# A change to a kernel

A Trainium2 kernel in Tile. Each change is traced through the code before it is run; then its result is given, and at the end why.

## The inputs

From the reference program:

~~~python
D_MODEL = 1024
BATCH = 1
SEQ = 256
DEPTH = 1
CHUNK = 64
EPS = 1e-6
RWKV_HEAD = 64
RWKV_HEADS = 8
RWKV_WIDTH = RWKV_HEADS * RWKV_HEAD
DECAY_LORA = 64
ICLR_LORA = 64
GATE_LORA = 128
GN_EPS = 64e-5
MLSTM_HEADS = 4
MLSTM_DK = 64
MLSTM_DV = 128
MLSTM_QK = MLSTM_HEADS * MLSTM_DK
MLSTM_WIDTH = MLSTM_HEADS * MLSTM_DV
CONV_WIDTH = 4
GATE_SOFTCAP = 15.0
MIX_WIDTH = RWKV_WIDTH + MLSTM_WIDTH
RWKV_COLS = 3 * RWKV_WIDTH + DECAY_LORA + ICLR_LORA + GATE_LORA
MLSTM_COLS = 2 * MLSTM_QK + 2 * MLSTM_WIDTH + 2 * MLSTM_HEADS
IN_COLS = RWKV_COLS + MLSTM_COLS
N_GROUPS = 4
EXPERTS_PER_GROUP = 8
N_EXPERTS = N_GROUPS * EXPERTS_PER_GROUP
TOP_K = 2
D_EXPERT = 256
DEPTH_2 = 2
N_EVEN = (DEPTH_2 + 1) // 2
N_ODD = DEPTH_2 // 2
GLA_HEADS = 4
GLA_DK = 64
GLA_DV = 128
GLA_RANK = 16
GLA_TAU = 16.0
GLA_CHUNK = 64
GLA_QK = GLA_HEADS * GLA_DK
GLA_V = GLA_HEADS * GLA_DV
SWA_HEADS = 8
SWA_KV_HEADS = 2
SWA_HEAD_DIM = 64
SWA_GROUP = SWA_HEADS // SWA_KV_HEADS
WINDOW = 128
def setup_inputs(seed=0):
    out = dict(first_inputs(seed))
    for name, value in second_inputs(seed + 1).items():
        if name != "x":
            out[name + "_2"] = value
    return out
def setup_inputs(seed=0):
    import zlib
    import numpy as np
    out = dict(_drawn_inputs(seed))
    spreads = {}
    factors = {'ada_b': 4.535,
     'mix_norm_w': 8.0,
     'rwkv_w_up': 25.304,
     'rwkv_k_k': 200.0,
     'rwkv_k_a': 4.478,
     'rwkv_gn_w': 64.0,
     'rwkv_gn_b': 200.0,
     'mlstm_conv_b': 200.0,
     'mlstm_i_b': 64.0,
     'mlstm_hn_w': 64.0,
     'ffn_norm_w': 34.528,
     'moe_b_group': 64.0,
     'moe_b_router': 64.0,
     'final_norm_w': 2.718,
     'gla_b_gate_2': 8.0,
     'gla_norm_w_2': 23.933,
     'attn_sinks_2': 200.0,
     'rwkv_w0': 8.0,
     'mlstm_conv_w': 8.0,
     'mlstm_f_b': 8.0,
     'ada_b_2': 2.956,
     'rel_bias_2': 20.594,
     'pool_scale_2': 5.947}
    for name, (base, spread) in spreads.items():
        noise = np.random.default_rng([zlib.crc32(name.encode()), seed]).standard_normal(out[name].shape)
        drawn = base * np.exp(spread * noise) if base else spread * noise
        out[name] = __import__('jax').numpy.asarray(drawn.astype(out[name].dtype))
    for name, factor in factors.items():
        out[name] = (out[name] * factor).astype(out[name].dtype)
    return out
~~~

## The kernel

This version passes the check below. Parts that the changes do not touch are left out, as marked.

~~~python
from contextlib import ExitStack
import numpy as np
import concourse.bass as bass
import concourse.tile as tile
from concourse import mybir
from concourse._compat import with_exitstack
F32 = mybir.dt.float32
F32R = mybir.dt.float32r
BF16 = mybir.dt.bfloat16
U32 = mybir.dt.uint32
I32 = mybir.dt.int32
AF = mybir.ActivationFunctionType
ALU = mybir.AluOpType
AX = mybir.AxisListType
PSUM = bass.MemoryType.PSUM
# ... lines 16 to 39 left out
def shape_constants():
# ... lines 41 to 50 left out
    put("ident", np.eye(128))
    same = (i[:, None] // 64 == i[None, :] // 64).astype(np.float32)
# ... lines 53 to 66 left out
    rst = np.ones((128, T), np.float32)
# ... lines 68 to 85 left out
class Net:
    def __init__(self, ctx, tc, I, const, out, dbg=None):
        self.tc, self.nc, self.I, self.out = tc, tc.nc, I, out
        self.dbg = dbg or {}
        self.cpool = ctx.enter_context(tc.tile_pool(name="const", bufs=1))
        self.wpool = ctx.enter_context(tc.tile_pool(name="wslots", bufs=NWSLOT))
        self.spool = ctx.enter_context(tc.tile_pool(name="wsplit", bufs=NSPLIT))
        self.tpool = ctx.enter_context(tc.tile_pool(name="work", bufs=NT4))
        self.mpool = ctx.enter_context(tc.tile_pool(name="misc", bufs=2))
        self.psum = ctx.enter_context(tc.tile_pool(name="psum", bufs=1, space=PSUM))
        self.dpool = ctx.enter_context(tc.tile_pool(name="scratch", bufs=1, space=bass.MemoryType.DRAM))
        self.const_ap = const
        self.lanes, self.done = [[], []], set()
# ... lines 99 to 101 left out
    def mm(self, out, lhsT, rhs, **kw):
        n = 1
        for d in out.shape[1:]:
            n *= d
        self.now += max(n * (4 if rhs.dtype == F32 else 1) / 2400.0, 0.055) * self.mm_scale
        self.nc.tensor.matmul(out, lhsT, rhs, **kw)
    def later(self, name, gen, lane=0):
        self.lanes[lane].append((name, gen))
    def step(self, lane):
        name, gen = self.lanes[lane][0]
        if next(gen, None) is None:
            self.done.add(name)
            self.lanes[lane].pop(0)
# ... lines 115 to 120 left out
    def fill(self, gap):
        end = self.now + gap
        while self.now < end:
            loaded = self.lanes[1] and self.arrival() + 2.0 <= self.now
            if self.lanes[0] and not (loaded and self.even and self.lanes[0][0][0] not in self.urgent):
                self.step(0)
                self.even = True
            elif loaded:
                self.step(1)
                self.even = False
            else:
                break
        self.now = max(self.now, end)
    def need(self, *names):
        for n in names:
            lane = next((i for i in range(2) if any(m == n for m, _ in self.lanes[i])), None)
            while n not in self.done:
                self.step(lane)
    def hi(self, n=400):
        return self.tc.high_priority(offset=n)
    def dump(self, name, t, idx=None):
        if name in self.dbg:
            d = self.dbg[name]
            self.nc.gpsimd.dma_start(d if idx is None else d[idx], t)
    def c(self, name):
# ... lines 146 to 152 stand in the diff
        return self.mpool.tile([128, n], dt, name=name, tag=f"t{n}", bufs=bufs)
    def vec(self, name, j=0):
        o = VEC_OFF[name] + j
        return self.vcol[:, o:o + 1]
    def slot(self):
        self.loaded = self.arrival()
        self.freed.append(self.loaded)
        return self.wpool.tile([128, 2048], F32, name="w", tag="w")
    def used(self, waits=True):
        self.freed[-1] = max(self.now, self.loaded + 2.0)
        if waits:
            self.now = self.freed[-1]
    def split(self, w, perm=None):
        nc = self.nc
        h = self.spool.tile([128, 1024], F32R, name="wh", tag="wh")
        l = self.spool.tile([128, 1024], F32R, name="wl", tag="wl")
        if perm is None:
            nc.scalar.copy(h, w)
            nc.vector.tensor_sub(l, w, h)
        else:
            (src, dst), n = perm, 1024 // 512
            for i in range(n):
                s = slice(i * 512, (i + 1) * 512)
                nc.scalar.copy(dst(h[:, s]), src(w[:, s]))
                nc.vector.tensor_sub(dst(l[:, s]), src(w[:, s]), dst(h[:, s]))
        return h, l
    def setup(self):
        nc, I = self.nc, self.I
        cp = self.cpool
# ... lines 182 to 192 left out
        for q in range(4):
            nc.tensor.transpose(p[:, q * 36:(q + 1) * 36], self.bias_rows[:, q * 128:(q + 1) * 128],
                                self.c("ident")[0:36, 0:36])
        self.biasT = cp.tile([128, 4, 36], F32, name="biasT")
        nc.vector.tensor_copy(self.biasT, p[:, 0:144].rearrange("p (q r) -> p q r", q=4))
        self.mixw = cp.tile([8, 128], F32, name="mixw")
        nc.scalar.dma_start(self.mixw, I["mix_norm_w"].rearrange("o (r q) -> (o r) q", q=128))
        vr = self.vr = self.t1("vr", 128, bufs=1)
        nc.vector.memset(vr[64:128, :], 0.0)
        self.ones = cp.tile([128, 128], F32, name="ones")
        nc.vector.memset(self.ones, 1.0)
# ... lines 204 to 207 left out
        cs = cp.tile([128, 2, 8], F32, name="csil")
        nc.vector.tensor_mul(cs, ccol, sg)
        self.csil = cs
        self.loaded += 5.0
    def setup_rest(self):
        nc, I = self.nc, self.I
        cp = self.cpool
# ... lines 215 to 228 left out
        for i, n in enumerate(("mlstm_i_b", "mlstm_f_b")):
            for a in range(2):
                small(self.gbias[:, a, 4 * i:4 * i + 4], I[n].to_broadcast([128, 4]))
        self.bias8 = cp.tile([128, 2, 8], F32, name="bias8")
        small(self.bias8, I["ada_b"][0, 3072:5120].rearrange("(s p j) -> p s j", s=2, j=8))
# ... lines 234 to 239 left out
    def setup_vectors(self):
        nc = self.nc
        cp = self.cpool
        p = self.ps("pvec")
        nc.tensor.transpose(p[:, :128], self.vr, self.c("ident"))
# ... lines 245 to 247 left out
        nc.vector.tensor_copy(self.ident_r, self.c("ident"))
# ... lines 249 to 254 left out
    def rsqrt(self, out, v):
        self.nc.gpsimd.tensor_tensor(out, v, self.mhalf.to_broadcast(list(v.shape)), op=ALU.pow)
# ... lines 257 to 261 left out
                o = a * 8 + 2 * hp
                self.mm(p[:, o:o + 2], sq[:, hp * T + a * 128:hp * T + a * 128 + 128], self.c("hsel"),
                                 start=True, stop=True)
        v = self.mpool.tile([128, 16], F32, name="hv", tag="hv")
        prep(v, p[:, :16])
        r = self.mpool.tile([128, 16], F32, name="hr", tag="hr")
        self.rsqrt(r, v)
        if between:
            between()
        return self.tok_bcast(r, 64)
    def tok_bcast(self, r, width):
        nc = self.nc
        rb = self.t4("rb")
        n = 1024 // width
        nc.vector.tensor_copy(rb.rearrange("p (u w) -> p u w", w=width), r[:, :, None].to_broadcast([128, n, width]))
        for b in range(2):
            p = self.ps("pbc")
            for i in range(2):
                for a in range(2):
                    o = a * 512 + (2 * b + i) * 128
                    nc.tensor.transpose(p[:, i * T + a * 128:i * T + a * 128 + 128], rb[:, o:o + 128], self.c("ident"))
            yield b, p
    def ada_load(self, srcs, k):
        n = 2048 // len(srcs)
        w = self.slot()
        for i, ap in enumerate(srcs):
# ... lines 288 to 313 stand in the diff
            w = self.ada_load(srcs, k)
            acc = w if acc is None else acc
            self.used(False)
            ck = self.csil[:, which, k:k + 1]
            for h in range(2):
                s = slice(h * 1024, (h + 1) * 1024)
                if k == 0:
                    nc.vector.tensor_scalar(acc[:, s], w[:, s], ck, None, op0=ALU.mult)
                else:
                    nc.vector.scalar_tensor_tensor(acc[:, s], w[:, s], ck, acc[:, s], op0=ALU.mult, op1=ALU.add)
# ... lines 324 to 339 stand in the diff
        d = self.t4("gdiag")
        nc.vector.tensor_mul(d.rearrange("p (j n) -> p j n", n=128), self.c("ident")[:, None, :].to_broadcast([128, 8, 128]),
                             m[:, 8 * half:8 * half + 8, None].to_broadcast([128, 8, 128]))
        for i in range(2):
            p = self.ps("pgate")
            self.mm(p, self.ones, d[:, i * 512:(i + 1) * 512], start=True, stop=True)
            nc.scalar.copy(g[:, i * 512:(i + 1) * 512], p)
        return g
    def combine(self, m, wname, w0, name):
        sc = self.cpool.tile([128, 8], F32, name=name)
        o = VEC_OFF[wname] + w0
        self.nc.vector.scalar_tensor_tensor(sc, m[:, 8:16], 1.0, self.vcol[:, o:o + 8], op0=ALU.add, op1=ALU.mult)
        return sc
    def squares(self, ss, a, c, x):
        junk = self.t4("junk")
        self.nc.scalar.activation(junk[:, :x.shape[1]], x, AF.Square, accum_out=ss[:, c, a:a + 1])
    def ss(self):
        return self.mpool.tile([128, 2, 2], F32, name="ss", tag="ss")
    def mean_square(self, ss):
        nc = self.nc
        v = self.mpool.tile([128, 2], F32, name="msq", tag="msq")
        nc.vector.tensor_add(v, ss[:, 0], ss[:, 1])
        nc.vector.tensor_scalar(v, v, 1.0 / D, EPS, op0=ALU.mult, op1=ALU.add)
        return v
    def rstd(self, ss):
        r = self.mpool.tile([128, 2], F32, name="rstd", tag="rstd")
        self.rsqrt(r, self.mean_square(ss))
        return r
    def scaled(self, x, r):
        xn = [self.t4("xn") for _ in range(2)]
# ... lines 370 to 374 left out
    def turn(self, xn):
        banks = [self.ps("ptr") for _ in range(4)]
        for a in range(2):
            for k in range(8):
                self.nc.tensor.transpose(banks[k // 2][:, (k % 2) * T + a * 128:(k % 2) * T + a * 128 + 128],
                                         xn[a][:, k * 128:(k + 1) * 128], self.c("ident"))
        return banks
    def modulate(self, banks, scale, shift, parts=True):
        nc = self.nc
        H = []
# ... lines 385 to 387 left out
        for b, p in enumerate(banks):
# ... lines 389 to 410 left out
    def cols(self, W, c0, n, perm=None, kcs=range(8)):
        self.jobs.append(self.col_pieces(W, c0, n, perm, kcs))
    def col_pieces(self, W, c0, n, perm, kcs):
        nc = self.nc
        per = 2048 // n
        v = W.rearrange("(k p) n -> p k n", p=128)
# ... lines 417 to 435 left out
    def chan_steps(self, n, H, evac):
        nc = self.nc
        banks = [self.ps("pB") for _ in range(n // 256)]
        for _ in range(n // 128):
            for kc, h, l in self.piece():
                _, hh, hl = H[kc // 4]
# ... lines 442 to 454 left out
    def tok_steps(self, n, lhs, banks, start=True, stop=True):
        nc = self.nc
        for m in range(n // 2):
            for i, (kc, h, l) in enumerate(self.piece()):
# ... lines 459 to 467 left out
    def all(gen):
        for _ in gen:
            pass
    @staticmethod
    def lhs_of(H):
        def f(kc):
            _, hh, hl = H[kc // 4]
# ... lines 475 to 485 left out
    def mixer_steps(self, name, n, r0, H, S):
        t = S[name] = self.t4(name)
        yield from self.chan_steps(n, H, lambda b, p: self.shift_evac(p, t[:, b * 512:(b + 1) * 512], r0 + 2 * b))
    def rwkv_prep(self, H, S):
# ... lines 490 to 500 left out
        for _ in range(4):
# ... lines 502 to 541 left out
        AR = [self.t4("AR") for _ in range(2)]
# ... lines 543 to 556 left out
        lam = self.mpool.tile([128, 4, 4], F32, name="lam", tag="lam", bufs=1)
# ... lines 558 to 582 left out
    def rwkv_core(self, S):
        nc = self.nc
        ident = self.c("ident")
# ... lines 586 to 588 left out
        mask = self.c("mask_si")[:, None, :].to_broadcast([128, 4, 128])
# ... lines 590 to 616 left out
        def chores():
            def turned(src, dst):
                for cp in range(2):
                    p = self.ps("ptk")
                    for hp in range(4):
                        nc.tensor.transpose(p[:, hp * 128:(hp + 1) * 128], src(hp)[:, cp * 128:cp * 128 + 128], ident)
                    nc.scalar.copy(dst(cp), p.rearrange("p (u j) -> p u j", j=64))
                    yield
            def tok(n):
                t = t512[n] = self.t4("tk" + n).rearrange("p (cp u j) -> p cp u j", cp=2, j=64)
                src = S[n]
                yield from turned(lambda hp: src[:, hp * T:(hp + 1) * T], lambda cp: t[:, cp])
# ... lines 629 to 632 left out
            yield from tok("kt")
            self.need("v")
            yield from tok("v")
            self.rwkv_bonus(S)
            yield
            yield from tok("bt")
            for _ in range(2):
                t = self.t4("RHS")
                rhs5.append(t.rearrange("p (u x j) -> p u x j", x=2, j=64))
            yield from turned(lambda hp: ar(hp)[:, 0], lambda cp: rhs5[cp][:, :, 0])
# ... lines 643 to 646 left out
        idv = ident.rearrange("p (cc b i) -> p cc b i", cc=2, b=4)
# ... lines 648 to 651 left out
        z = [self.t4("Zp") for _ in range(2)]
# ... lines 653 to 657 left out
        nc.vector.tensor_mul(T3, pb.rearrange("p (c x i) -> p c x i", c=16, x=2),
                             self.c("neg_low16").rearrange("p (c i) -> p c i", c=16)[:, :, None, :]
                             .to_broadcast([128, 16, 2, 16]))
        nc.scalar.copy(N3, T3)
        self.fill(2.0)
        for j in range(1, 15):
            n, m = j, 15 - j
            tm = self.mpool.tile([128, 112], F32, name="subt", tag="subt", bufs=1)
            tm = tm[:, :2 * n * m].rearrange("p (c x i) -> p c x i", c=n, x=2)
            nc.vector.tensor_mul(tm, N3[:, j:j + 1, :, j + 1:].to_broadcast([128, n, 2, m]),
                                 T3[:, 0:n, :, j:j + 1].to_broadcast([128, n, 2, m]))
# ... lines 669 to 680 left out
        idu = ident.rearrange("p (b u) -> p b u", b=4)[:, :, 0:16]
        for h in range(2):
# ... lines 683 to 687 left out
            nc.vector.tensor_add(o, p.rearrange("p (c b u) -> p u b c", c=8, b=4),
                                 self.c("eye64").rearrange("p (b c) -> p b c", b=4)[:, None, :, 8 * h:8 * h + 8]
                                 .to_broadcast([128, 16, 4, 8]))
        self.fill(1.0)
        for cp in range(2):
            p = self.ps("put")
            for u in range(8):
                for cc in range(2):
                    self.mm(p[P(cc), u * 64:(u + 1) * 64], u8(Tm, cp)[P(cc), u], ident[P(cc), P(cc)],
# ... lines 697 to 706 left out
        for li, lev in enumerate(LEVELS):
            lm = self.c(f"lev{lev}")[:, None, :].to_broadcast([128, 8, 64])
# ... lines 709 to 723 left out
        for _ in chore:
            pass
        vt, bk, kk = t512["v"], t512["bt"], t512["kt"]
        W = []
        for cp in range(2):
# ... lines 729 to 737 left out
            w = self.t4("W")
# ... lines 739 to 748 left out
            W.append(w.rearrange("p (u x j) -> p u x j", x=2, j=64))
# ... lines 750 to 753 left out
        for cc in range(2):
            cps = [cp for cp in range(2) if 2 * cp + cc in (1, 2)]
            p = self.ps("pm")
            for hp in range(4):
                for hh in range(2):
                    cp = cps[0]
                    u = 2 * hp + hh
                    self.mm(p[P(hh), hp * 64:(hp + 1) * 64], W[cp][P(cc), u, 0], bk[P(cc), cp, u],
# ... lines 762 to 767 left out
            for i, cp in enumerate(cl):
                for hp in range(4):
                    for hh in range(2):
# ... lines 771 to 774 left out
                        self.mm(o, bk[P(cc), cp, u], W[cp][P(cc), u, 1], start=False, stop=True,
                                         skip_group_check=True)
            for i, cp in enumerate(cl):
# ... lines 778 to 781 left out
            for i, cp in enumerate(cl):
                for hp in range(4):
                    for hh in range(2):
                        u = 2 * hp + hh
                        self.mm(p[P(hh), (i * 4 + hp) * 64:(i * 4 + hp + 1) * 64], W[cp][P(cc), u, 0],
                                         ABK[cp, hh][P(cc), 0, hp, 1], start=True, stop=True)
            for i, cp in enumerate(cl):
# ... lines 789 to 795 left out
            p = self.ps("py")
            for hp in range(4):
                for hh in range(2):
                    for cp in range(2):
                        u = 2 * hp + hh
                        o = p[P(hh), (hp * 2 + cp) * 64:(hp * 2 + cp + 1) * 64]
                        self.mm(o, W[cp][P(cc), u, 1], ABK[cp, hh][P(cc), 0, hp, 1],
# ... lines 803 to 811 left out
        for c in range(1, 4):
            zn = zt[:, c % 2]
            lam = S["lam"][:, :, c - 1:c].to_broadcast([128, 4, 64])
# ... lines 815 to 864 left out
    def mlstm_gates(self, H, S):
# ... lines 866 to 873 left out
        gt = S["gt"] = self.mpool.tile([128, 2, 8], F32, name="gt", tag="gt", bufs=1)
        nc.vector.tensor_add(gt, p[:, :16].rearrange("p (a g) -> p a g", a=2), self.gbias)
        yield 1.0
    def mlstm_qk(self, H, S):
# ... lines 878 to 890 left out
        yield from self.chan_steps(512, H, conv)
    def mlstm_v(self, H, S):
        vb = [self.ps("pv") for _ in range(2)]
        v = S["v"] = self.t4("vm")
        yield from self.tok_steps(8, self.lhs_of(H), vb)
        for a in range(2):
            self.nc.scalar.copy(v[:, a * 512:(a + 1) * 512], vb[a])
    def mlstm_o(self, H, S):
        og = S["og"] = self.t4("og")
        yield from self.chan_steps(512, H, lambda b, p: self.nc.scalar.activation(
            og[:, b * 512:(b + 1) * 512], p, AF.Sigmoid))
    def mlstm_core(self, S):
        nc = self.nc
        m = lambda n, w=8: self.mpool.tile([128, 2, w], F32, name=n, tag=n, bufs=1)
# ... lines 905 to 930 left out
        self.mm(p[:, 4:8], self.ones, lf[:, 0], start=False, stop=False, skip_group_check=True)
# ... lines 932 to 934 left out
        at = m("ga", 4)
# ... lines 936 to 938 left out
        for a in range(2):
            nc.tensor.transpose(p[0:4, a * 128:(a + 1) * 128], at[:, a], self.c("ident"))
# ... lines 941 to 948 left out
        for a in range(2):
            nc.tensor.transpose(p[:, a * 4:a * 4 + 4], gr[:, a * 128:(a + 1) * 128], self.c("ident")[0:4, 0:4])
# ... lines 951 to 955 left out
        num = [self.ps("pnum") for _ in range(2)]
        pden = self.ps("pden")
        for hp in range(2):
            pb = self.ps("pgb")
            for i in range(2):
                self.mm(pb[:, i * T:(i + 1) * T], self.c("ident")[0:4, 2 * hp + i:2 * hp + i + 1].to_broadcast([4, 128]),
# ... lines 962 to 971 left out
            for i in range(2):
# ... lines 973 to 988 left out
                self.mm(pden[:, h:h + 1], pm[:, 0:128], self.ones[:, 0:1], start=first, stop=True,
                                 skip_group_check=True)
                self.mm(pden[:, 4 + h:5 + h], pm[:, 128:256], self.ones[:, 0:1], start=False, stop=False,
                                 skip_group_check=True)
                self.mm(pden[:, 4 + h:5 + h], pm[:, T:T + 128], self.ones[:, 0:1], start=False, stop=True,
# ... lines 994 to 1000 left out
        for h in range(4):
            for a in range(2):
                o = a * 4 + h
                self.mm(p[:, o:o + 1], sq[:, h * T + a * 128:h * T + a * 128 + 128], self.ones[:, 0:1],
                                 start=True, stop=True)
        yield 1.0
        qd = self.mpool.tile([128, 8], F32, name="qd", tag="qd", bufs=1)
# ... lines 1008 to 1010 left out
        q2 = self.mpool.tile([128, 8], F32, name="q2", tag="q2", bufs=1)
        nc.vector.scalar_tensor_tensor(q2, qd, EPS, qd, op0=ALU.mult, op1=ALU.mult)
        vv = self.mpool.tile([128, 8], F32, name="vv", tag="vv", bufs=1)
        nc.vector.scalar_tensor_tensor(vv, p[:, 0:8], 1.0 / 128, q2, op0=ALU.mult, op1=ALU.add)
        r = self.mpool.tile([128, 8], F32, name="rr", tag="rr", bufs=1)
# ... lines 1016 to 1045 left out
    def out_proj_half(self, W, H, half, banks, start, ss=None):
        for c in range(2):
            self.cols(W, c * 512, 512, kcs=range(4 * half, 4 * half + 4))
        for c in range(2):
            yield from self.tok_steps(4, self.lhs_of(H), [banks[a, c] for a in range(2)], start, not start)
            if not start:
                self.add_gated([banks[a, c] for a in range(2)], c, ss)
    def bcast_row(self, ap, name):
        t = self.t4(name)
        self.nc.gpsimd.dma_start(t, ap.to_broadcast([128, D]))
        return t
    def moe_consts(self, small):
        nc, I = self.nc, self.I
        cp = self.cpool
# ... lines 1060 to 1063 left out
        small(self.bgr[:, 0:4], I["moe_b_group"].to_broadcast([128, 4]))
        small(self.bgr[:, 4:36], I["moe_b_router"].to_broadcast([128, 32]))
        self.fnw = cp.tile([128, 8], F32, name="fnw")
        small(self.fnw, I["ffn_norm_w"].rearrange("o (p j) -> p (o j)", j=8))
    def route(self, ss, scale, shift):
# ... lines 1069 to 1071 left out
        small = lambda n, *shape, dt=F32: cp.tile([128, *shape], dt, name=n, tag=n, bufs=1)
# ... lines 1073 to 1075 left out
        xp = [self.t4("xp") for _ in range(2)]
# ... lines 1077 to 1081 left out
        xh = S["xh"] = [self.t4("xph", F32R) for _ in range(2)]
        xl = S["xl"] = [self.t4("xpl", F32R) for _ in range(2)]
# ... lines 1084 to 1092 left out
        nc.vector.tensor_add(lg, p[:, :72].rearrange("p (a n) -> p a n", a=2),
                             self.bgr[:, None, :].to_broadcast([128, 2, 36]))
# ... lines 1095 to 1110 left out
        nc.vector.tensor_tensor(oh, io[:, None, 0:4].to_broadcast([128, 2, 4]), gi.to_broadcast([128, 2, 4]),
                                op=ALU.is_equal)
        me = small("me", 2, 4, 8)
        nc.vector.tensor_mul(me, lg[:, :, 4:36].rearrange("p a (g e) -> p a g e", g=4),
                             oh[:, :, :, None].to_broadcast([128, 2, 4, 8]))
# ... lines 1116 to 1126 left out
        nc.vector.tensor_tensor(w8, io[:, None, None, 0:8].to_broadcast([128, 2, 2, 8]),
                                ei[:, :, :, None].to_broadcast([128, 2, 2, 8]), op=ALU.is_equal)
# ... lines 1129 to 1131 left out
        ohb = oh[:, :, :, None].to_broadcast([128, 2, 4, 8])
        nc.vector.tensor_mul(B.rearrange("p a (g e) -> p a g e", g=4), b8[:, :, None, :].to_broadcast([128, 2, 4, 8]), ohb)
        p = self.ps("ppos")
        self.mm(p[:, 0:32], self.c("striu"), B[:, 0], start=True, stop=True)
        self.mm(p[:, 32:64], self.ones, B[:, 0], start=False, stop=False, skip_group_check=True)
# ... lines 1137 to 1145 left out
        OH = S["OH"] = [self.t4("OH", F32R) for _ in range(2)]
        def one_hot(e0, n):
            for a in range(2):
                nc.vector.tensor_tensor(OH[a][:, e0 * 32:(e0 + n) * 32].rearrange("p (e s) -> p e s", s=32),
                                        self.c("slots")[:, None, :].to_broadcast([128, n, 32]),
                                        pos[:, a, e0:e0 + n, None].to_broadcast([128, n, 32]), op=ALU.is_equal)
# ... lines 1152 to 1156 left out
        nc.vector.tensor_mul(w8, w8, wt[:, :, :, None].to_broadcast([128, 2, 2, 8]))
        nc.vector.tensor_add(b8, w8[:, :, 0], w8[:, :, 1])
        cw = S["cw"] = small("cw", 2, 32)
        nc.vector.tensor_mul(cw.rearrange("p a (g e) -> p a g e", g=4), b8[:, :, None, :].to_broadcast([128, 2, 4, 8]), ohb)
# ... lines 1161 to 1163 left out
    def gather(self, S, g):
        xg = [self.t4("xg") for _ in range(2)]
# ... lines 1166 to 1185 left out
    def slot_weights(self, S):
        nc = self.nc
        ow = [self.t4("OHw") for _ in range(2)]
        for a in range(2):
            nc.gpsimd.tensor_tensor(ow[a].rearrange("p (e s) -> p e s", s=32),
                                    S["OH"][a].rearrange("p (e s) -> p e s", s=32),
                                    S["cw"][:, a, :, None].to_broadcast([128, 32, 32]), op=ALU.mult)
        yield
        OT = S["OT"] = [self.t4("OT", F32R) for _ in range(2)]
# ... lines 1195 to 1203 left out
        for g in range(8):
            for a in range(2):
                self.mm(cwp[:, g:g + 1], ow[a][:, g * 128:(g + 1) * 128], self.ones[:, 0:1],
                        start=(g == 0 and a == 0), stop=(a == 1), skip_group_check=True)
        cws = S["cws"] = self.mpool.tile([128, 8], F32, name="cws", tag="cws", bufs=1)
        nc.vector.tensor_copy(cws, cwp[:, 0:8])
        p = self.ps("pov")
        nc.tensor.transpose(p[0:1, 0:128], S["mx"], self.c("ident"))
        m1 = self.mpool.tile([1, 1], F32, name="om1", tag="om1", bufs=1)
        nc.vector.tensor_reduce(m1, p[0:1, 0:128], axis=AX.X, op=ALU.max)
        fi = S["flag"] = self.mpool.tile([1, 1], I32, name="ofl", tag="ofl", bufs=1)
        nc.vector.tensor_scalar(fi, m1, CAP - 0.5, None, op0=ALU.is_gt)
        yield
    def overflow(self, S, gate):
        nc, tc, I = self.nc, self.tc, self.I
# ... lines 1219 to 1221 left out
        with tc.If(fl != 0):
            co = mp.tile([128, 2, 32], F32, name="cwo", tag="cwo", bufs=1)
# ... lines 1224 to 1226 left out
            yo = [self.t4("yov") for _ in range(2)]
            for a in range(2):
                nc.vector.memset(yo[a], 0.0)
            with tc.For_i(0, 32, 1) as e:
                part = lambda t: self.spool.tile([128, 1024], F32, name="wo", tag=t)
                wg, wu, wd = ([part("wh"), part("wl")] for _ in range(3))
# ... lines 1233 to 1241 left out
                cc = mp.tile([128, 1, 2], F32, name="ccol", tag="occ", bufs=1)
                nc.gpsimd.dma_start(cc, cd[bass.ds(e, 1)].rearrange("o p a -> p o a"))
                for a in range(2):
                    pg = self.ps("pog")
                    for m, w in enumerate((wg, wu)):
# ... lines 1247 to 1258 left out
                    for k in range(2):
                        nc.tensor.transpose(pT[:, k * 128:(k + 1) * 128], act[:, k * 128:(k + 1) * 128], self.c("ident"))
# ... lines 1261 to 1272 left out
    def moe_loads(self):
        I = self.I
        Wg, Wu, Wd = I["moe_w_gate"][0], I["moe_w_up"][0], I["moe_w_down"][0]
        w = self.moe_w = {}
        def rows(W, key):
            w[key] = self.slot()
            self.nc.sync.dma_start(w[key], W.rearrange("(p j) n -> p (j n)", j=8))
# ... lines 1280 to 1282 left out
        for g in range(9):
            for ep in range(2):
                if g < 8:
                    for e in (4 * g + 2 * ep, 4 * g + 2 * ep + 1):
                        rows(Wg[e], ("g", e))
                        yield
                        rows(Wu[e], ("u", e))
# ... lines 1290 to 1294 left out
    def moe(self, S, ss):
        nc = self.nc
        w = self.moe_w
        acc = {(a, c): self.ps("pacc") for a in range(2) for c in range(2)}
        chores = self.attn_consts()
        weights = self.slot_weights(S)
        def more(n):
            for _ in range(n):
# ... lines 1303 to 1318 left out
        def down(g, t):
            pT = self.ps("paT")
            for k in range(2):
                nc.tensor.transpose(pT[:, k * 128:(k + 1) * 128], t[:, k * 128:(k + 1) * 128], self.c("ident"))
# ... lines 1323 to 1337 left out
            for c in range(2):
                s = slice(c * 512, (c + 1) * 512)
                for a in range(2):
                    o = S["OT"][g // 4][:, (g % 4) * T + a * 128:(g % 4) * T + a * 128 + 128]
                    self.mm(acc[a, c], o, yh[:, s], start=(g == 0), stop=False)
                    self.mm(acc[a, c], o, yl[:, s], start=False, stop=(g == 7))
                if g == 7:
                    self.add_gated([acc[a, c] for a in range(2)], c, ss)
# ... lines 1346 to 1369 left out
    def attn_consts(self):
        nc, I = self.nc, self.I
        cp = self.cpool
        self.sink = cp.tile([128, 8], F32, name="sink")
        nc.gpsimd.dma_start(self.sink, I["attn_sinks_2"].to_broadcast([128, 8]))
# ... lines 1375 to 1387 left out
        rows = self.t4("brow")
        nc.gpsimd.memset(rows[0:8, 0:384], NEG)
        p = self.ps("prr")
        self.mm(p[0:8, 0:128], bv, self.c("ident_rev"), start=True, stop=True)
        nc.vector.tensor_copy(rows[0:8, 128:256], p[0:8, 0:128])
        brow = self.dpool.tile([8, 384], F32, name="brow_d")
        nc.gpsimd.dma_start(brow, rows[0:8, 0:384])
# ... lines 1395 to 1407 left out
    def load_bias(self):
        t = [self.t4("bias") for _ in range(2)]
# ... lines 1410 to 1412 left out
    def attn_in(self, H, S):
        nc, I = self.nc, self.I
        W = I["attn_w_in_2"][0]
        self.cols(W, 2064, 256)
        src = lambda t: t.rearrange("p (g i d) -> p i g d", g=2, i=4)
        dst = lambda t: t.rearrange("p (i g d) -> p i g d", g=2, i=4)
        self.cols(W, 1552, 512, (src, dst))
        for c0 in (0, 512, 1024):
            self.cols(W, c0, 512)
# ... lines 1422 to 1451 left out
        nc.vector.tensor_sub(c3(ed), c3(cs)[:, :, 63:64].to_broadcast([128, 8, 64]), c3(cs))
# ... lines 1453 to 1458 left out
        pk, pv = self.ps("psk"), self.ps("psv")
        for _ in range(2):
            for kc, h, l in self.piece():
                _, hh, hl = H[kc // 4]
# ... lines 1463 to 1466 left out
                for a in range(2):
                    ta = slice((kc % 4) * T + a * 128, (kc % 4) * T + a * 128 + 128)
                    o = pv[:, a * 128:(a + 1) * 128]
# ... lines 1470 to 1474 left out
        nc.scalar.copy(skv[:, T:2 * T], pv[:, 0:T])
# ... lines 1476 to 1483 left out
        def values():
            vb = [self.ps("pgv") for _ in range(2)]
            gv = S["gv"] = self.t4("gv")
            yield from self.tok_steps(8, self.lhs_of(H), vb)
            for a in range(2):
                nc.scalar.copy(gv[:, a * 512:(a + 1) * 512], vb[a])
        def gate():
# ... lines 1491 to 1495 left out
            yield from self.chan_steps(512, H, silu)
        self.later("gqk", self.chan_steps(512, H, qk))
        self.later("gv", values())
        self.later("gg", gate())
    def gla(self, S):
# ... lines 1501 to 1504 left out
        at = self.t4("gat")
        atv = at[:, 0:512].rearrange("p (hh u i) -> p hh u i", hh=2, u=4)
        nc.gpsimd.memset(at[:, 0:512], 0.0)
        for hh in range(2):
# ... lines 1509 to 1515 left out
            nc.vector.copy_predicated(atv[:, hh], self.gmask[:, None, :].to_broadcast([128, 4, 64]),
# ... lines 1517 to 1520 left out
        for hp in range(2):
            for cp in range(2):
                o = (cp * 2 + hp) * 128
                nc.tensor.transpose(p[:, o:o + 128], ke[:, hp * T + cp * 128:hp * T + cp * 128 + 128], self.c("ident"))
# ... lines 1525 to 1528 left out
        pd = [self.ps("pds") for _ in range(2)]
# ... lines 1530 to 1560 left out
        for hh in range(2):
# ... lines 1562 to 1566 left out
            pv = p.rearrange("p (hp c s) -> p hp c s", hp=2, c=4)
            nc.vector.tensor_add(o5[:, :, hh, 1:4], o5[:, :, hh, 1:4], pv[:, :, 1:4])
# ... lines 1569 to 1572 left out
        for h in range(4):
            for a in range(2):
                c = a * 4 + h
                self.mm(p[:, c:c + 1], sq[:, h * T + a * 128:h * T + a * 128 + 128], self.ones[:, 0:1],
                                 start=True, stop=True)
        v = self.mpool.tile([128, 8], F32, name="vv", tag="vv", bufs=1)
        nc.vector.tensor_scalar(v, p[:, 0:8], 1.0 / 128, EPS, op0=ALU.mult, op1=ALU.add)
        r = self.mpool.tile([128, 8], F32, name="rr", tag="rr", bufs=1)
# ... lines 1581 to 1588 left out
    def swa(self, S, bias):
# ... lines 1590 to 1594 left out
        def scores(i, g):
# ... lines 1596 to 1603 left out
            m = self.mpool.tile([128, 8], F32, name="sm", tag="sm", bufs=4)
# ... lines 1605 to 1621 left out
        def turned(t):
            pr, pt = t[:, 384:768], t[:, 0:384]
            p = self.ps("pst")
            nc.tensor.transpose(p[:, 0:128], pr[:, T:384], self.c("ident"))
            nc.tensor.transpose(p[:, 128:256], pr[:, 0:128], self.c("ident"))
            nc.tensor.transpose(p[:, 256:384], pr[:, 128:256], self.c("ident"))
# ... lines 1628 to 1641 left out
        live = {}
# ... lines 1643 to 1653 left out
    def row_pieces(self, W, r0):
        nc = self.nc
        for half in range(2):
            w = self.slot()
            r = r0 + half * 256
            nc.sync.dma_start(w.rearrange("p (k n) -> p k n", k=2), W[r:r + 256, :].rearrange("(k p) n -> p k n", p=128))
            for k in range(2):
                h, l = self.split(w[:, k * 1024:(k + 1) * 1024])
                yield [(half * 2 + k, h, l)]
    def mlp_announce(self, w1, w2):
        for g in range(9):
            if g < 8:
                self.cols(w1, g * 512, 512)
            if g > 0:
                self.jobs.append(self.row_pieces(w2, (g - 1) * 512))
    def mlp(self, H, ss):
        nc = self.nc
        banks = {(a, c): self.ps("pm2") for a in range(2) for c in range(2)}
        pend = None
        for g in range(9):
            if g < 8:
                sq = self.t4("fsq")
                fh, fl = self.t4("fh", F32R), self.t4("fl", F32R)
                def evac(b, p, sq=sq, fh=fh, fl=fl):
                    s = slice(b * 512, (b + 1) * 512)
                    nc.scalar.activation(sq[:, s], p, AF.Relu)
                    nc.vector.tensor_mul(sq[:, s], sq[:, s], p)
                    nc.scalar.copy(fh[:, s], sq[:, s])
# ... lines 1682 to 1687 stand in the diff
                    for kc, h, l in self.piece():
                        first, last = gp == 0 and kc == 0, gp == 7 and kc == 3
                        for c in range(2):
                            cs = slice(c * 512, (c + 1) * 512)
                            for a in range(2):
                                ts = slice(kc * T + a * 128, kc * T + a * 128 + 128)
                                o = banks[a, c]
                                self.mm(o, ph[:, ts], h[:, cs], start=first, stop=False)
                                self.mm(o, ph[:, ts], l[:, cs], start=False, stop=False)
                                self.mm(o, pl[:, ts], h[:, cs], start=False, stop=last)
            pend = cur
        for c in range(2):
            self.add_gated([banks[0, c], banks[1, c]], c, ss)
    def pool_mixer(self, H, ss):
        nc, I = self.nc, self.I
        w = self.slot()
        nc.sync.dma_start(w.rearrange("p (g k n) -> p g k n", g=4, k=2),
                          I["pool_w_2"][0].rearrange("g (k p) n -> p g k n", p=128))
        psr = self.bcast_row(I["pool_scale_2"], "psr")
        nc.gpsimd.tensor_tensor(self.gate, self.gate, psr, op=ALU.mult)
        WS = [self.split(w[:, s * 1024:(s + 1) * 1024]) for s in range(2)]
        banks = {(a, c): self.ps("ppl") for a in range(2) for c in range(2)}
        for gi, win in enumerate((2, 4, 8, 16)):
            hv = H[gi // 2][0][:, (gi % 2) * 512:(gi % 2 + 1) * 512].rearrange("p (c t) -> p c t", c=2)
            cur = hv
            tt = self.t4("plw")
            bufs = [tt[:, 0:512].rearrange("p (c t) -> p c t", c=2), tt[:, 512:1024].rearrange("p (c t) -> p c t", c=2)]
            sh = 1
            k = 0
            while sh < win:
                nxt = bufs[k % 2]
# ... lines 1719 to 1724 left out
            nc.vector.tensor_mul(cur[:, :, 0:16], cur[:, :, 0:16], corr[:, None, :].to_broadcast([128, 2, 16]))
            nxt = bufs[k % 2]
            nc.vector.scalar_tensor_tensor(nxt, cur, 1.0 / win, hv, op0=ALU.mult, op1=ALU.subtract)
            th = self.t4("plh", F32R)
            ph, pl = th[:, 0:512], th[:, 512:1024]
            flat = nxt.rearrange("p c t -> p (c t)")
            nc.scalar.copy(ph, flat)
            nc.vector.tensor_sub(pl, flat, ph)
            for kc in range(2):
                o = ((gi * 2 + kc) % 4) * 256
                h, l = (t[:, o:o + 256] for t in WS[gi // 2])
                for a in range(2):
                    ts = slice(kc * T + a * 128, kc * T + a * 128 + 128)
                    ob = banks[a, gi // 2][:, (gi % 2) * 256:(gi % 2 + 1) * 256]
                    self.mm(ob, ph[:, ts], h, start=(kc == 0 and gi % 2 == 0), stop=False, skip_group_check=True)
                    self.mm(ob, ph[:, ts], l, start=False, stop=False, skip_group_check=True)
                    self.mm(ob, pl[:, ts], h, start=False, stop=(kc == 1), skip_group_check=True)
        for c in range(2):
            self.add_gated([banks[0, c], banks[1, c]], c, ss)
    def ada1(self, a, b, name, out, tokens=True):
        W = self.I["ada_w"][0]
        srcs = [W[:, 1024 * a:1024 * a + 1024], W[:, 1024 * b:1024 * b + 1024]] if b != a + 1 else \
            [W[:, 1024 * a:1024 * a + 2048]]
        self.later(name, self.ada_steps(0, srcs, [2 * a, 2 * b] if tokens else None, name, out), lane=1)
    def ada2(self, l, s, name, out):
# ... lines 1750 to 1767 stand in the diff
        for a in range(2):
            for c in range(2):
                self.squares(ss, a, c, self.x[:, a, c * 512:(c + 1) * 512])
        xt = self.turn(self.normed(ss))
        self.all(gen)
        W = I["w_in"][0]
        for c0, n in ((1536, 256), (512, 512), (0, 512), (1024, 512), (1792, 512), (2304, 512), (2816, 512)):
            self.cols(W, c0, n)
        self.ahead(1)
        p = self.ps("pvec")
        nc.tensor.transpose(p[:, 0:8], self.mixw, self.c("ident")[0:8, 0:8])
        m = A["m"]["m"]
        sc = self.cpool.tile([128, 8], F32, name="sc_m")
        nc.vector.scalar_tensor_tensor(sc, m[:, 8:16], 1.0, p[:, 0:8], op0=ALU.add, op1=ALU.mult)
        H = self.modulate(xt, sc, m)
        self.setup_vectors()
        S, M = {}, {}
        self.later("mg", self.mlstm_gates(H, M))
        self.later("r", self.mixer_steps("r", 512, 0, H, S))
        self.later("v", self.mixer_steps("v", 512, 8, H, S))
        self.later("mqk", self.mlstm_qk(H, M))
        self.later("mv", self.mlstm_v(H, M))
        self.later("mo", self.mlstm_o(H, M))
        self.ada1(2, 5, "g1", A["g1"])
        self.ada1(3, 4, "f", A["f"], tokens=False)
        self.ada2(0, 0, "ada00", A["00"])
        self.ada2_gates(0, "gates20", A["g20"])
        self.ada2(0, 1, "ada01", A["01"])
# ... lines 1796 to 1798 left out
        self.later("core", self.mlstm_core(M))
# ... lines 1800 to 1809 left out
        self.gate = self.ada_gate(A["g1"]["m"], 0, "g_m")
# ... lines 1811 to 1815 left out
        for _ in range(3):
            next(self.expert_loads)
        self.all(self.out_proj_half(I["w_out"][0], HH, 1, banks, False, ss))
        for _ in range(4):
# ... lines 1820 to 1822 left out
        mf = A["f"]["m"]
        scf = self.cpool.tile([128, 8], F32, name="sc_f")
        nc.vector.scalar_tensor_tensor(scf, mf[:, 8:16], 1.0, self.fnw, op0=ALU.add, op1=ALU.mult)
        R = self.route(ss, scf, mf)
        R["gate"] = A["g1"]["m"]
        ss = self.ss()
        late = {}
        def hook(g):
            if g == 4:
                late["fw"] = self.bcast_row(I["final_norm_w"].rearrange("(o d) -> o d", o=1), "fw")
            if g == 6:
                late["bias"] = self.load_bias()
        self.hook = hook
        self.moe(R, ss)
        self.dump("x2", self.x)
        y = [self.t4("y") for _ in range(2)]
        sy = self.ss()
        for a in range(2):
            nc.vector.tensor_mul(y[a], self.x[:, a], late["fw"])
        for a in range(2):
            for c in range(2):
                self.squares(sy, a, c, y[a][:, c * 512:(c + 1) * 512])
        r1 = self.rstd(ss)
        q = self.mpool.tile([128, 2], F32, name="q12", tag="q12", bufs=1)
        nc.vector.tensor_mul(q, r1, r1)
        sy2 = self.ss()
        nc.vector.tensor_mul(sy2, sy, q[:, None, :].to_broadcast([128, 2, 2]))
        r2 = self.rstd(sy2)
        nc.vector.tensor_mul(q, r1, r2)
        xn = self.scaled(lambda a: y[a], q)
        self.need("ada00")
        H = self.modulate(self.turn(xn), A["00"]["sc"], A["00"]["m"])
        for a in range(2):
# ... lines 1856 to 1864 stand in the diff
        self.need("gqk", "gv", "gates20")
        self.gate = self.ada_gate(A["g20"]["m"], 0, "g00")
        HH = [None, self.split_act(osw)]
        banks = {(a, c): self.ps("po") for a in range(2) for c in range(2)}
        self.later("po", self.out_proj_half(I["attn_w_out_2"][0], HH, 1, banks, True))
        og = self.gla(S)
        self.dump("og", og)
        self.need("po")
        HH[0] = self.split_act(og)
        ss = self.ss()
        self.all(self.out_proj_half(I["attn_w_out_2"][0], HH, 0, banks, False, ss))
        self.dump("x4", self.x)
        self.mlp_announce(I["mlp_w1_2"][0], I["mlp_w2_2"][0])
        self.ahead(1)
        self.need("ada01")
# ... lines 1880 to 1885 stand in the diff
        self.gate = self.ada_gate(A["g21"]["m"], 0, "g10")
        H = self.norm_T(ss, A["10"]["sc"], A["10"]["m"])
        ss = self.ss()
        self.pool_mixer(H, ss)
        self.dump("x6", self.x)
        self.mlp_announce(I["mlp_w1_2"][1], I["mlp_w2_2"][1])
        self.ahead(1)
        self.need("ada11")
        self.gate = self.ada_gate(A["g21"]["m"], 1, "g11")
        H = self.norm_T(ss, A["11"]["sc"], A["11"]["m"])
        fw = self.bcast_row(I["final_norm_w_2"].rearrange("(o d) -> o d", o=1), "fw2")
        ss = self.ss()
        self.mlp(H, ss)
        ot = [self.t4("ot") for _ in range(2)]
        self.final_norm(ss, fw, lambda a: ot[a])
        for a in range(2):
            nc.sync.dma_start(self.out[0, a * 128:(a + 1) * 128, :], ot[a])
@with_exitstack
def tile_net(ctx, tc, ins, const, out, dbg=None):
    net = Net(ctx, tc, ins, const, out, dbg)
    if True:
        net.run()
_INS = ['x', 'c', 'ada_w', 'ada_b', 'mix_norm_w', 'w_in', 'rwkv_mu', 'rwkv_w0', 'rwkv_w_up', 'rwkv_a0', 'rwkv_a_up',
        'rwkv_g_up', 'rwkv_k_k', 'rwkv_k_a', 'rwkv_r_k', 'rwkv_gn_w', 'rwkv_gn_b', 'mlstm_conv_w', 'mlstm_conv_b',
        'mlstm_i_b', 'mlstm_f_b', 'mlstm_hn_w', 'w_out', 'ffn_norm_w', 'moe_w_group', 'moe_b_group', 'moe_w_router',
        'moe_b_router', 'moe_w_gate', 'moe_w_up', 'moe_w_down', 'final_norm_w', 'c_2', 'norm_w_2', 'ada_w_2',
# ... lines 1912 to 1914 left out
def kernel(**inputs):
    import concourse.bacc as _bacc
    from concourse.bass_utils import run_bass_kernel_spmd as _run
# ... lines 1918 to 1924 left out
    const = nc.dram_tensor("in_const_dram", CONST.shape, F32, kind="ExternalInput").ap()
# ... lines 1926 to 1930 left out
~~~

## The check

Each version is built for the chip and then run in the instruction-level simulator with its race detector on. The run must end, and the outputs must be finite and agree with the reference within bounds. A version can fail by a data race, a semaphore race, a deadlock, NaN or inf, wrong values, a read of memory that it has not written, or a refusal by the build. The simulator fills memory that was never written with NaN and refuses most reads of bytes that still belong to an earlier tile. Tile gives a tile its slot at its first write; tiles of one tag take their slots in the order in which the code first writes them, while other ready work may be reordered; a deadlock over slots is found when the kernel is built. The race detector takes semaphore waits and drains, with what follows from them, as order. Queue order serves between TensorE's matmuls and transposes, except in the row-tile case below; on another engine it does not order a compute instruction's write after an earlier compute instruction's read, whatever the distance. It also counts as data races, when nothing orders them, two engines on one PSUM bank and 32-partition quadrant, reads included; two matmuls from different row tiles of one tiling mode into one bank and quadrant; and two Pool instructions in which different Q7 cores both read or both write the same 16 partitions, the cores being counted from each operand's start partition. A wait on an engine's compute instruction covers its earlier compute instructions. Most reads of SBUF or PSUM bytes last written under another tensor's name are refused, padding included.

## Change 1, to the kernel above

~~~diff
--- before.py
+++ after.py
@@ -146,7 +146,7 @@
         o, n = COFF[name]
         return self.cs[:, o:o + n]
     def ps(self, name, tag="mm"):
-        return self.psum.tile([128, 512], F32, name=name, tag=tag, bufs=8)
+        return self.psum.tile([128, 512], F32, name=name, tag=tag, bufs={"mm": 7, "ada": 1}[tag])
     def t4(self, name, dt=F32):
         return self.tpool.tile([128, 1024], dt, name=name, tag="t4")
     def t1(self, name, n=256, dt=F32, bufs=2):
@@ -288,26 +288,42 @@
             self.nc.sync.dma_start(w[:, i * n:(i + 1) * n], ap.rearrange("(p j) n -> j p n", j=8)[k])
         self.small_loads()
         return w
-    def ada_first(self, srcs, out):
-        nc = self.nc
-        p = self.ps("pada")
+    def ada_steps(self, which, srcs, rows, name, out):
+        nc = self.nc
+        acc = self.ps("pada", "ada")
         for k in range(8):
             w = self.ada_load(srcs, k)
             for j in range(4):
-                nc.tensor.matmul(p[32 * j:32 * j + 32, :], self.csil[:, 0, k:k + 1].to_broadcast([128, 32]),
+                nc.tensor.matmul(acc[32 * j:32 * j + 32, :], self.csil[:, which, k:k + 1].to_broadcast([128, 32]),
                                  w[:, j * 512:(j + 1) * 512], start=(k == 0), stop=(k == 7))
             self.used()
             self.now += 1.0
-            yield
-        s = self.t4("adas")[:, 0:512]
-        nc.vector.tensor_copy(s, p)
-        p = self.ps("padt")
-        for q in range(4):
-            nc.tensor.transpose(p[:, q * 128:(q + 1) * 128], s[:, q * 128:(q + 1) * 128], self.c("ident"))
-        m = out["m"] = self.cpool.tile([128, 16], F32, name="ada_m")
-        nc.vector.tensor_add(m.rearrange("p (j q) -> p q j", q=4),
-                             p.rearrange("p (q r) -> p q r", r=128)[:, :, 0:128:32], self.biasT[:, :, 0:4])
-    def ada_steps(self, which, srcs, rows, name, out):
+            if k < 7:
+                yield 2.9
+        t = self.t4("adas")
+        s = t[:, 0:512]
+        nc.vector.tensor_copy(s, acc)
+        m = out["m"] = self.cpool.tile([128, 16], F32, name=name)
+        if rows:
+            p = self.ps("padt")
+            for q in range(4):
+                nc.tensor.transpose(p[:, q * 128:(q + 1) * 128], s[:, q * 128:(q + 1) * 128], self.c("ident"))
+            for i, r0 in enumerate(rows):
+                nc.vector.tensor_add(m[:, 8 * i:8 * i + 8].rearrange("p (j q) -> p q j", q=4),
+                                     p.rearrange("p (q r) -> p q r", r=128)[:, :, 64 * i:64 * i + 64:32],
+                                     self.biasT[:, :, r0:r0 + 2])
+        else:
+            for b in range(2):
+                p = self.ps("padt")
+                for i in range(4):
+                    nc.tensor.transpose(p[0:64, i * 128:(i + 1) * 128], s[:, 4 * b + i:512:8], self.c("ident"))
+                pv = p.rearrange("p (i r) -> p i r", r=128)
+                for j in range(4):
+                    o, q = (j // 2) * 8 + 4 * b, slice(64 * (j % 2), 64 * (j % 2) + 64)
+                    nc.vector.tensor_copy(m[q, o:o + 4], pv[0:64, :, 32 * j])
+            nc.vector.tensor_add(m, m, self.bias8.rearrange("p s j -> p (s j)"))
+        yield 2.9
+    def ada_vector(self, which, srcs, rows, name, out):
         nc = self.nc
         acc = None
         for k in range(8):
@@ -324,16 +340,11 @@
             yield 2.9
         p = self.ps("padt")
         for i in range(16):
-            w = acc[:, i * 128:(i + 1) * 128] if rows else acc[:, (i // 8) * 1024 + i % 8:(i // 8) * 1024 + 1024:8]
-            self.mm(p[:, i:i + 1], w, self.ones[:, 0:1], start=True, stop=True)
+            self.mm(p[:, i:i + 1], acc[:, i * 128:(i + 1) * 128], self.ones[:, 0:1], start=True, stop=True)
         m = out["m"] = self.cpool.tile([128, 16], F32, name=name)
-        if rows:
-            for i, r0 in enumerate(rows):
-                nc.vector.tensor_add(m[:, 8 * i:8 * i + 8].rearrange("p (j q) -> p q j", q=4),
-                                     p[:, 8 * i:8 * i + 8].rearrange("p (j q) -> p q j", q=4),
-                                     self.biasT[:, :, r0:r0 + 2])
-        else:
-            nc.vector.tensor_add(m, p[:, 0:16], self.bias8.rearrange("p s j -> p (s j)"))
+        for i, r0 in enumerate(rows):
+            nc.vector.tensor_add(m[:, 8 * i:8 * i + 8].rearrange("p (j q) -> p q j", q=4),
+                                 p[:, 8 * i:8 * i + 8].rearrange("p (j q) -> p q j", q=4), self.biasT[:, :, r0:r0 + 2])
     def ada_gate(self, m, half, name):
         nc = self.nc
         g = self.t4(name)
@@ -1682,6 +1693,9 @@
                     nc.vector.tensor_sub(fl[:, s], sq[:, s], fh[:, s])
                 self.all(self.chan_steps(512, H, evac))
                 cur = (g, fh, fl)
+            for _ in range(3):
+                if self.lanes[1]:
+                    self.step(1)
             if pend is not None:
                 gp, ph, pl = pend
                 for _ in range(4):
@@ -1750,18 +1764,18 @@
         W = self.I["ada_w_2"][l, s]
         r = 12 + 6 * (2 * l + s)
         def steps():
-            yield from self.ada_steps(1, [W[:, 0:2048]], [r, r + 2], name, out)
+            yield from (self.ada_vector if l else self.ada_steps)(1, [W[:, 0:2048]], [r, r + 2], name, out)
             out["sc"] = self.combine(out["m"], "norm_w_2", (2 * l + s) * 8, name + "s")
         self.later(name, steps(), lane=1)
     def ada2_gates(self, l, name, out):
         r = 12 + 12 * l + 4
         srcs = [self.I["ada_w_2"][l, s][:, 2048:3072] for s in range(2)]
-        self.later(name, self.ada_steps(1, srcs, [r, r + 6], name, out), lane=1)
+        self.later(name, (self.ada_vector if l else self.ada_steps)(1, srcs, [r, r + 6], name, out), lane=1)
     def run(self):
         nc, I = self.nc, self.I
         A = {n: {} for n in ("m", "g1", "f", "00", "g20", "01", "10", "g21", "11")}
         self.setup()
-        gen = self.ada_first([I["ada_w"][0][:, 0:2048]], A["m"])
+        gen = self.ada_steps(0, [I["ada_w"][0][:, 0:2048]], [0, 2], "ada_m", A["m"])
         self.setup_rest()
         next(gen), next(gen)
         ss = self.ss()
@@ -1856,9 +1870,6 @@
             nc.scalar.activation(self.x[:, a], y[a], AF.Copy, scale=r1[:, a:a + 1])
         self.dump("x3", self.x)
         S = {}
-        self.ada2(1, 0, "ada10", A["10"])
-        self.ada2_gates(1, "gates21", A["g21"])
-        self.ada2(1, 1, "ada11", A["11"])
         self.attn_in(H, S)
         osw = self.swa(S, late["bias"])
         self.dump("os", osw)
@@ -1880,6 +1891,9 @@
         self.gate = self.ada_gate(A["g20"]["m"], 1, "g01")
         H = self.norm_T(ss, A["01"]["sc"], A["01"]["m"])
         ss = self.ss()
+        self.ada2(1, 0, "ada10", A["10"])
+        self.ada2_gates(1, "gates21", A["g21"])
+        self.ada2(1, 1, "ada11", A["11"])
         self.mlp(H, ss)
         self.dump("x5", self.x)
         self.need("ada10", "gates21")
~~~

### Trace

1. Hunks in order.
- `ps`: tag "mm" drops from 8 to 7 banks; new tag "ada" has 1.
- `ada_steps` becomes the TensorE form: `acc` in tag "ada", tile `adas`, `padt`, `m`, with a transpose path for `rows` and another for `rows=None`.
- The old vector form becomes `ada_vector` and loses its `rows=None` branch.
- `mlp`: three `self.step(1)` per group `g`.
- `ada2`, `ada2_gates`: `l=0` uses `ada_steps`, `l=1` uses `ada_vector`. `run` starts with `ada_steps(0, ..., [0, 2], "ada_m", ...)`.
- The three `l=1` jobs move from before `attn_in` to just before the first `mlp`.

2. PSUM space. Each tile is 512 fp32 = 2 KiB, one bank. 7 + 1 = 8 banks, which fits exactly.

3. Accumulation in `acc`. At k=0 four matmuls with `start=True` write partitions 0-31, 32-63, 64-95, 96-127. The Trainium skill, "PSUM — Partial Sum Buffer", states that a first matmul clears the bits only over its bank on the quadrants it writes. So j=1 leaves the bits of j=0 alone. Trips k=1 to 7 add. All four use the full 128 rows as one row tile, and they differ only in column tile. No other tile shares the single "ada" bank. The sums are intact.

4. The "ada" slot. Can two jobs hold it at once? `step` advances only `self.lanes[lane][0]`, so lane 1 runs g1, f, ada00, gates20, ada01 one after another. The first generator is drained by `self.all(gen)` before these are queued. Each job's `nc.vector.tensor_copy(s, acc)` is written before the next job's first matmul. That copy needs a "t4" slot for `adas`; NT4 is left out. The tile is short-lived, but it is a new t4 demand inside `rwkv_core`.

5. Values, `rows` path. `s[32j+r, c]` holds output column 512j+c. After transpose q, `p[x, q*128+32j]` holds column 512j+128q+x. For i=0 the slice `0:64:32` picks j=0,1. For i=1, `64:128:32` picks j=2,3. The destination `m[:, 8i+4j'+q]` is column block 4(2i+j')+q, the same layout that `ada_vector` builds with `acc[:, i*128:(i+1)*128]`. With rows [0, 2] the bias slices 0:2 and 2:4 join to the old `biasT[:, :, 0:4]`. For two sources, n=1024, so quadrants 0-1 hold the first source and 2-3 the second, matching `rows[i]`. The values agree.

6. Values, `rows=None` path (job f). The target follows `bias8`: `m[x, 8s+j']` is column 1024s+8x+j'. The slice `s[:, 4b+i:512:8]` has 64 elements: b=0,i=0 gives 0..504; b=1,i=3 gives 7..511. So `p[u, i*128+r] = s[r, 4b+i+8u]`, and r=32j gives column 512j+8u+4b+i = 1024(j//2) + 8(64(j%2)+u) + 4b+i. The destination partition is 64(j%2)+u and the column is (j//2)*8+4b+i. These match. Over b and j, columns 0..15 on both partition halves are written before `tensor_add(m, m, ...)`. Reads stay in `pv[0:64]`, the written partitions.

7. Legality there. The copy reads PSUM partitions 0-63 and writes SBUF from partition 0 or 64, both quadrant starts, with one PSUM input. The final add has both SBUF inputs starting at partition 0. Whether a 64-partition copy may shift by 64 partitions, the Trainium skill does not say directly; this stays a minor open point.

8. Yields. `ada_steps` yields 2.9 at k=0..6 and once at the end, never None, so `step` marks a job done only after `m` and `combine` are traced. `next(gen), next(gen)` covers k=0,1.

9. Moved jobs in `mlp`. `ada_vector` yields 8 times, and a ninth step finishes it: 27 steps for three jobs, and 9 groups × 3 = 27. Any earlier lane-1 job is finished by `self.need("ada01")`. `need("ada10", "gates21")` and `need("ada11")` still precede the reads of `m`. In `ada_vector`, `acc` keeps one "w" slot for eight loads while `mlp` streams through the same pool. NWSLOT and `piece` are left out, so that count cannot be formed. `padt` is taken after `chan_steps` has traced its evacuations: 4 `pm2` + 2 `pB` + 1 = 7, and the `pB` banks free without later work.

10. Does every region live within 7 "mm" banks? A new tile waits for a free slot; a deadlock arises if 7 tiles are held by readers that depend on the eighth tile's first write, or on work behind it.
- Start: `xt` holds 4 `ptr` banks until `modulate`; `padt` and `pvec` add 1 each. At most 6, since `pada` has left the tag.
- `pool_mixer`: 4. Second `mlp`: 4 + 2 = 6.
- `mlstm_core`: 2 `pnum` + `pden` + `pgb` + unseen tiles. It runs as a lane-0 job inside a left-out stretch of `run`, and the banks held around it are not printed.
- `moe`: 4 `pacc` from g=0 to g=7, plus `cwp`, `pov`, `prr`, `paT`, and the gate, up, down and `gather` banks in left-out lines. Printed long holders are 4, leaving 3 rotating where 4 were available.
- `gla`: up to 4 `po` banks, held until the second `out_proj_half`, plus 2 `pds`, plus at most one `p`, gives at most 7 from printed lines. `tok_bcast` adds `pbc` one at a time, each handed to its consumer before the next.
- `swa`: the `live` pipeline interleaves with "gqk", "gv", "gg", each holding 2 banks across yields; its own depth is left out.
No printed region needs an eighth bank. `gla` stays within 7.

11. Cross-tag wait. Lane-1 steps are interleaved by `fill`. At a job's end `padt` is allocated and its readers are traced in the same step, before the yield. So it holds nothing across foreign code. In the `rows=None` path the second `padt` follows the readers of the first. Before the change, `ada_steps` also took one `padt` at that point, then out of 8 banks. The new timing (`self.used()`, `self.now += 1.0`) shifts where that demand lands, possibly in `rwkv_core`, whose bank counts are mostly left out.

12. Races. `acc` is written by TensorE and read by VectorE once, after k=7. All readers of each `padt` are on VectorE, so no two engines read one bank. Tile orders the reuse of the "ada" slot by the release after the copy. The removed `ada_first` held no manual waits. The names `g1`, `f`, `ada00` are distinct `cpool` tiles, as before.

13. Weighing. Indices, accumulation bits and first writes close in steps 3, 5 and 6. No fault is certain from the printed lines. The main remaining risk is a slot deadlock at build from 7 "mm" banks in `gla`, `moe` or `rwkv_core`, then the "w" pool in `mlp`, then the shifted copy. The riskiest new access is `tensor_copy(m[q, o:o + 4], pv[0:64, :, 32 * j])`, whose source is covered by the transposes into `p[0:64, i * 128:(i + 1) * 128]`. The forecast is a pass, with deadlock the likeliest failure.

Verdict before the run: it passes the check (chance of passing: 57 in 100).

### Result

The version passed the check.

## Why change 1 passed

A near version deadlocked:

~~~text
DeadlockException: Deadlock detected!
Tile pog_3037 (needed by I-3002, BassTileConditionalBlock from kernel.py::1233) is waiting for a slot of tag 'mm' of pool 'psum' (bufs=8); only 1 of that tag's slots is held (by pada_2097), but this control-flow block can't start until as many are free as its body uses.
Tile w_3144 (needed by I-3145, InstDMACopy from kernel.py::1290) is waiting for a slot of tag 'w' (without tag= or offset=, a tile's tag is its name) of pool 'wslots' (bufs=8); all of that tag's slots are held by w_2863, w_2865, w_2867, w_2905, w_2907, w_2909, w_2911, w_3142.
[cut]
~~~

From that version to this one:

~~~diff
--- before.py
+++ after.py
@@ -147,5 +147,5 @@
         return self.cs[:, o:o + n]
     def ps(self, name, tag="mm"):
-        return self.psum.tile([128, 512], F32, name=name, tag=tag, bufs=8)
+        return self.psum.tile([128, 512], F32, name=name, tag=tag, bufs={"mm": 7, "ada": 1}[tag])
     def t4(self, name, dt=F32):
         return self.tpool.tile([128, 1024], dt, name=name, tag="t4")
@@ -291,5 +291,5 @@
     def ada_steps(self, which, srcs, rows, name, out):
         nc = self.nc
-        acc = self.ps("pada")
+        acc = self.ps("pada", "ada")
         for k in range(8):
             w = self.ada_load(srcs, k)
~~~

The fragile place is the lifetime of `acc`. It is first written at k=0 and released only by `nc.vector.tensor_copy(s, acc)` after k=7, with 7 yields in between. Lane-1 jobs are stepped piecemeal by `fill`, and "ada00" is, in the printed lines, forced to finish only by `self.need("ada00")` after `self.moe(R, ss)`. A half-done job can therefore hold its bank across `with tc.If(fl != 0)` in `overflow`.

The deciding rule comes from the message: in the near version this control-flow block cannot start until as many slots of the tag are free as its body uses. In the near version `acc = self.ps("pada")` took an "mm" slot. `pada_2097` held 1 of 8, and at `bufs=8` the 7 free slots were too few for the block that needs `pog_3037`. This version builds with 7 "mm" slots in all, so the body does not need 8 banks at once; the two runs fit a body that takes every slot of the tag, though its tile count is not printed. The release of `pada_2097` likely needed job steps traced after the block; the message is cut and does not name the job. The wait of `w_3144` is likely a consequence.

Here `acc = self.ps("pada", "ada")` with `bufs={"mm": 7, "ada": 1}[tag]` puts the long holder in its own tag, so it cannot take an "mm" slot from the block, and 7 + 1 = 8 banks still fit. The kernel before the change was protected because lane-1 jobs accumulated in a "w" slot, and the `pada` of `ada_first` was drained by `self.all(gen)`. A chip run of this version: not run.

The trace in hindsight. The reasons miss the demonstrated risk: step 10 lists regions without `overflow` and its `tc.If`, and step 4 tests the "ada" tag only for sharing between jobs, not for what it keeps out of "mm". Steps 3, 5 and 6 carried the forecast; their indices recount correctly, as do the 27 steps of step 9.



Steps 4, 9, 10 and 11 rested on left-out lines (NT4, NWSLOT, `piece`, bank counts in `moe`, `swa`, `gla`, `rwkv_core`). The result settles those slot doubts, since the kernel was built. It settles the shifted copy of step 7 for the build and the simulator only.

To carry over. When a change makes a PSUM tile live across the yields of an interleaved generator, check whether it can be held at a `tc.If` block whose body allocates from the same tag, since the block may then be short of the free slots it waits for.
